# A change to a kernel

A Trainium2 kernel in raw Bass. Each change is traced through the code before it is run; then its result is given, and at the end why.

## The inputs

From the reference program:

~~~python
D_MODEL = 1024
BATCH = 1
SEQ = 512
DEPTH = 1
N_HEADS = 16
N_KV_HEADS = 2
GROUP = N_HEADS // N_KV_HEADS
HEAD_DIM = 64
WINDOW = 128
BLOCK = 128
ATTN_SCALE = 1.0 / math.sqrt(HEAD_DIM)
NEG_INF = -1e30
POOL_WINDOWS = (2, 4, 8, 16)
N_POOL_GROUPS = len(POOL_WINDOWS)
POOL_GROUP = 128
POOL_W = N_POOL_GROUPS * POOL_GROUP
Q_W = N_HEADS * HEAD_DIM
KV_W = N_KV_HEADS * HEAD_DIM
IN_W = Q_W + 2 * KV_W + POOL_W + 2 * D_MODEL
SPLITS = (Q_W, Q_W + KV_W, Q_W + 2 * KV_W, Q_W + 2 * KV_W + POOL_W, Q_W + 2 * KV_W + POOL_W + D_MODEL)
PEER_HEADS = 8
N_KEYS = 128
N_EXPERTS = N_KEYS * N_KEYS
D_KEY = 256
D_HALF = D_KEY // 2
PEER_TOPK = 16
PEER_CHUNK = 128
EPS = 1e-5
MIX_WIDTH = D_MODEL
ATTN_WIDTH = MIX_WIDTH // 2
ATTN_HEADS = ATTN_WIDTH // HEAD_DIM
SGU_WIDTH = MIX_WIDTH - ATTN_WIDTH
SGU_GROUP_DIM = 64
SGU_GROUPS = SGU_WIDTH // SGU_GROUP_DIM
SGU_CHUNK = 128
DILATED_PATTERNS = ((128, 1), (512, 4), (2048, 16))
BLOCK_Q = 128
ROPE_THETA = 500000.0
def setup_inputs(seed=0):
    out = dict(first_inputs(seed))
    for name, value in second_inputs(seed + 1).items():
        if name != "x":
            out[name + "_2"] = value
    return out
def setup_inputs(seed=0):
    import zlib
    import numpy as np
    out = dict(_drawn_inputs(seed))
    spreads = {}
    factors = {'attn_sinks': 5.386, 'sgu_ln_gain_2': 6.123, 'sgu_ln_bias_2': 33.727}
    for name, (base, spread) in spreads.items():
        noise = np.random.default_rng([zlib.crc32(name.encode()), seed]).standard_normal(out[name].shape)
        drawn = base * np.exp(spread * noise) if base else spread * noise
        out[name] = __import__('jax').numpy.asarray(drawn.astype(out[name].dtype))
    for name, factor in factors.items():
        out[name] = (out[name] * factor).astype(out[name].dtype)
    return out
~~~

## The kernel

This version passes the check below. Parts that the changes do not touch are left out, as marked.

~~~python
from contextlib import ExitStack
import numpy as np
import concourse.bass as bass
from concourse import mybir
BF16, F32, F32R, I32, U32 = mybir.dt.bfloat16, mybir.dt.float32, mybir.dt.float32r, mybir.dt.int32, mybir.dt.uint32
ALU, ACT, AX = mybir.AluOpType, mybir.ActivationFunctionType, mybir.AxisListType
P = 128
SEQ, D = 512, 1024
TILES = SEQ // P
CHUNKS = D // P
ITEM = 2048
RING, LEAD = 4, 3
HEADS, KV_HEADS, DH = 16, 2, 64
Q_W, KV_W, POOL_W = HEADS * DH, KV_HEADS * DH, 512
# ... lines 15 to 25 left out
GROUPS = KEYS // J
# ... lines 27 to 32 left out
EARLY = 23
SPILLED = EARLY - AHEAD
# ... lines 35 to 39 left out
HEADS2, W2 = 8, 512
EPS2, LN_EPS = 1e-6, 1e-5
# ... lines 42 to 45 left out
def value_order():
    late, spilled = list(range(EARLY, GROUPS)), list(range(SPILLED))
    order = list(range(SPILLED, EARLY))
# ... lines 49 to 62 left out
    at, out = 0, {}
# ... lines 64 to 77 left out
class Ledger:
# ... lines 79 to 90 left out
    def up(self, name, *event, by=1):
        self.count[name] = self.count.get(name, 0) + by
        if event:
            self.mark(name, *event)
        return self.sem(name), by
    def mark(self, name, *event):
        assert event not in self.marks, event
        self.marks[event] = (name, self.count.get(name, 0))
    def at(self, *event):
        if self.known is None:
            return None, 0
        name, value = self.known[event]
        return self.sem(name), value
    def now(self, name):
        return self.sem(name), self.count.get(name, 0)
class Queue:
    def __init__(self, engine):
        self.do, self.seen = engine, {}
    def wait_ge(self, sem, value):
        if sem is not None and self.seen.get(id(sem), 0) < value:
            self.seen[id(sem)] = value
            self.do.wait_ge(sem, value)
# ... lines 113 to 118 left out
def build(nc, t, out):
# ... lines 120 to 122 left out
    with ExitStack() as ctx:
        led = Ledger(lambda name: ctx.enter_context(nc.semaphore(name)))
        up, at, mark, now = led.up, led.at, led.mark, led.now
# ... lines 126 to 136 left out
        stats = fixed("stats", [64])
        newton = fixed("newton", [3, 4])
# ... lines 139 to 143 left out
        xt = [h.rearrange("p n c t -> p c n t") for h in (xt_high, xt_low)]
# ... lines 145 to 167 left out
        items = [w_all[n] for n in range(WEIGHTS_BEFORE_PEER)]
# ... lines 169 to 182 left out
        NORM_AT = area_size // 32 * 32 - 12288
        usual_buffers = norm_buffers("tile", NORM_AT)
# ... lines 185 to 201 left out
        gate = [place(f"gate_{n}", 76288 + n * 2048, [SEQ])[:, :] for n in range(4)]
# ... lines 203 to 262 left out
        v2 = place("v2", 16384, [TILES, W2])
# ... lines 264 to 271 left out
        o2 = place("o2", 0, [TILES, W2])
        w_sp = place("w_sp", 73728, [8, P])
        square_v = [place(f"square_v_{n}", 82048 + n * 1024, [W2 // 2]).bitcast(BF16)[:, :] for n in range(2)]
        y2 = [place(f"y2_{n}", 8192 + n * 4096, [D])[:, :] for n in range(2)]
        ff = (place("ff_high", 0, [FF_PARTS[0], SEQ], F32R), place("ff_low", 24576, [FF_PARTS[0], SEQ], F32R))
        down = place("down", 49152, [TILES, D])
        act_g = [place(f"act_g_{n}", 65536 + n * 2048, [SEQ])[:, :] for n in range(4)]
        units = [(blk, g, four) for blk in range(TILES) for g in range(KV_HEADS) for four in range(2)]
# ... lines 280 to 290 stand in the diff
        row_steps, gelu_group = [], None
        for k in range(GROUPS):
            long = k + AHEAD < GROUPS and ORDER[k + AHEAD] >= EARLY
            seen = (row_steps[-1] if k else ROWS_EARLY) + (ROWS_LONG_GROUP if long else ROWS_GROUP)
            if gelu_group is None:
                seen = min(seen, PAIRS)
            row_steps.append(min(seen, ROWS_OF_TILE))
            if seen == PAIRS and gelu_group is None:
# ... lines 299 to 301 left out
        class Norm:
            def __init__(self, tag, src, width, eps, gain, chunk0, ready, buffers, on_scalar=False, after=(),
                         dst_after=(), order=range(TILES), follows=None, stat=0, iterated=False):
                self.tag, self.src, self.width, self.eps, self.gain, self.chunk0 = tag, src, width, eps, gain, chunk0
                self.ready, (self.normed, self.squared), self.on_scalar = ready, buffers, on_scalar
# ... lines 307 to 312 stand in the diff
                n = self.order.index(tile)
                if n >= 2:
                    return "turned", self.tag, self.order[n - 2], self.width // 512 - 1
                if self.follows:
                    return "turned", self.follows.tag, self.follows.order[TILES - 2 + n], self.follows.width // 512 - 1
            def stats(self, kind, tile):
                c = self.stat + 4 * ("squares", "variance", "inverse").index(kind) + tile
                return stats[:, c:c + 1]
            def where(self, tile, half):
                c0 = self.chunk0 + half * 4
                return slice(None), tile, slice(c0, c0 + 4)
            def done(self, tile):
                return ("xt_low", self.tag, tile, self.width // 512 - 1)
        mix_norm = Norm("mix", lambda n: resid[:, n, :], D, EPS1, "g_mix", 0, lambda n: ("x_in", n), usual_buffers)
        ffn_norm = Norm("ffn", lambda n: resid[:, n, :], D, EPS1, "g_ffn", 0, lambda n: ("mixed", n, 1), usual_buffers,
                        after=(("merged_low", CHUNKS - 1),))
        end_norm = Norm("end", lambda n: resid[:, n, :], D, EPS1, None, 0, lambda n: ("peered", n), final_buffers,
                        on_scalar=True, after=(("weight_low", GROUPS - 1),))
# ... lines 331 to 342 stand in the diff
                        on_scalar=True)
        def tensor_program(pe):
            T = pe.do
            freed = [None] * 8
            rings = {"all": [0, 8, 0], "attn": [0, 6, 0], "fill": [6, 2, 0], "out": [0, 6, 0], "hidden": [6, 2, 0]}
            taken = [0]
            def claim(ring, job, freed_by):
                first, size, n = rings[ring]
                rings[ring][2] += 1
                b = first + n % size
                if freed[b]:
                    pe.wait_ge(*at(*freed[b]))
                freed[b] = freed_by
                led.homes[job] = b
                return banks[b]
            def mm3(o, l, r, first, last):
                T.matmul(o, l[0], r[0], start=first, stop=False)
                T.matmul(o, l[0], r[1], start=False, stop=False)
                return T.matmul(o, l[1], r[0], start=False, stop=last)
            def take():
                n = taken[0]
                taken[0] += 1
                return n, (high_items[n % RING], low_items[n % RING])
            def wait_item(n):
                pe.wait_ge(*at("item_low", n))
            def turn_norm(norm, tile, ring="all"):
                s = norm.buffer(tile)
                pe.wait_ge(*at("normed", norm.tag, tile))
                pe.wait_ge(*at("small_in"))
                for half in range(norm.width // 512):
                    bank = claim(ring, ("turned", norm.tag, tile, half), ("gained", norm.tag, tile, half))
                    for c in range(4):
                        f = (half * 4 + c) * P
                        done = T.transpose(bank[:, c * P:(c + 1) * P], s[:, f:f + P], ident)
                    done.then_inc(*up("banks_filled", "turned", norm.tag, tile, half))
            def feature_steps(kind, x, ready, count, ring):
                k = x[0].shape[1]
                for pair in range(count // 2):
                    n, w = take()
                    wait_item(n)
                    for e in range(2):
# ... lines 384 to 391 left out
                        done.then_inc(*up("banks_filled", kind, c))
# ... lines 393 to 398 left out
            def products(bank, kk, chunks, x, tile, w, k_items):
                for c in range(chunks[kk]):
                    first, last = kk == 0 and c == 0, kk == k_items - 1 and c == chunks[kk] - 1
                    done = mm3(bank, [of_tile(h, 4 * kk + c, tile) for h in x],
                               [h[:, c * 512:(c + 1) * 512] for h in w], first, last)
                return done
            def token_major(job, x, k_items, ready, freed_by, k_last=4):
                chunks = [4] * (k_items - 1) + [k_last]
                outs = [claim("all", (*job, tile), freed_by(tile)) for tile in range(TILES)]
                for kk in range(k_items):
                    n, w = take()
                    wait_item(n)
                    for tile in range(TILES):
                        for c in range(chunks[kk]):
                            pe.wait_ge(*at(*ready(4 * kk + c, tile)))
                        done = products(outs[tile], kk, chunks, x, tile, w, k_items)
                        if kk == k_items - 1:
                            done.then_inc(*up("banks_filled", *job, tile))
                        elif tile == TILES - 1:
                            done.then_inc(*up("items_used", "item_used", n))
                    if kk == k_items - 1:
                        mark("banks_filled", "item_used", n)
            def token_major_by_tile(job, x, k_items, ready, freed_by, steps, turn_stage, k_last=4):
                chunks = [4] * (k_items - 1) + [k_last]
                held = [take() for _ in range(k_items)]
                steps = list(steps)
                for tile in range(TILES):
                    bank = claim("all", (*job, tile), freed_by(tile))
                    for kk, (n, w) in enumerate(held):
                        wait_item(n)
                        for c in range(chunks[kk]):
                            pe.wait_ge(*at(*ready(4 * kk + c, tile)))
                        done = products(bank, kk, chunks, x, tile, w, k_items)
                        if tile == TILES - 1 and kk < k_items - 1:
                            done.then_inc(*up("items_used", "item_used", n))
                    done.then_inc(*up("banks_filled", *job, tile))
# ... lines 435 to 496 left out
            fill, filled = feature_steps("pool", xt, ready, 4, "fill"), 0
# ... lines 498 to 518 left out
            for pair in range(4):
                for kind in ("ga", "gp"):
                    n, w = take()
                    wait_item(n)
                    for e in range(2):
# ... lines 524 to 529 left out
                        done.then_inc(*up("banks_filled", kind, c))
# ... lines 531 to 574 left out
            held = {}
# ... lines 576 to 595 left out
            def turn_choices(tile):
# ... lines 597 to 605 left out
                done.then_inc(*up("banks_filled", "pair", tile))
# ... lines 607 to 635 left out
            for k in range(GROUPS - 1):
                pair = [take() for _ in range(2)]
                pe.wait_ge(*at("weight_low", k))
                for e, (n, v) in enumerate(pair):
# ... lines 640 to 643 left out
                    done.then_inc(*up("items_used", "item_used", n))
# ... lines 645 to 651 left out
            pair = [take() for _ in range(2)]
# ... lines 653 to 659 left out
                    done.then_inc(*up("banks_filled", "value", tile, half))
# ... lines 661 to 670 left out
            def token_major_all(job, made):
                token_major(job, xt, 2, by_tile_ready(pre_norm), lambda tile: (made, *job[1:], tile))
            token_major_all(("v_gate",), "v_gate_made")
            token_major_all(("u_gate",), "u_made")
            token_major_all(("qk", 0), "qk_made")
            for g in range(8):
                bank = claim("all", ("spatial", g), ("gated", g))
                pe.wait_ge(*at("v_normed", TILES - 1))
                pe.wait_ge(*at("causal"))
                T.matmul(bank[:, 0:256], w_sp[:, g, :], v_gate[:, :, g * DH:(g + 1) * DH], start=True,
# ... lines 681 to 690 stand in the diff
                    pe.wait_ge(*at("rotated", tile))
                    for c in range(4):
# ... lines 693 to 700 stand in the diff
                for par in range(2):
                    rows = slice(par * DH, (par + 1) * DH)
                    bank = claim("attn", ("score2", u, par), ("masked2", u, par))
# ... lines 704 to 717 left out
            def values2(u):
# ... lines 719 to 721 left out
                for par in range(2):
                    head = 2 * cc + par
                    for kb in range(tile + 1):
                        pe.wait_ge(*at("v2_made", kb))
                        done = T.matmul(bank[:, par * DH:(par + 1) * DH], prob2[u % 2][:, par, kb * P:(kb + 1) * P],
                                        v2[:, kb, head * DH:(head + 1) * DH], start=kb == 0, stop=kb == tile)
                done.then_inc(*up("banks_filled", "o2_product", u))
            held = [take() for _ in range(4)]
# ... lines 730 to 736 stand in the diff
                    for c in range(4):
                        done = mm3(y2_banks[half], [of_tile(h, 4 + c, tile) for h in xt],
                                   [h[:, c * 512:(c + 1) * 512] for h in w], c == 0, False)
                    if tile == BACKWARD[-1]:
# ... lines 741 to 747 stand in the diff
                        done = mm3(y2_banks[half], [of_tile(h, c, tile) for h in xt],
                                   [h[:, c * 512:(c + 1) * 512] for h in w], False, c == 3)
# ... lines 750 to 755 stand in the diff
                if 0 <= s - 3 < len(units2):
                    values2(s - 3)
# ... lines 758 to 773 stand in the diff
                        pe.wait_ge(*at(*ff_norm.done(BACKWARD[-1])))
                        for e in range(2):
                            c = 2 * pair + e
                            bank = claim("all", (kind + "_product", part, c), (kind, part, c))
                            for k in range(CHUNKS):
                                done = mm3(bank, [h[:, k * 256 + e * P:k * 256 + (e + 1) * P] for h in w],
                                           [h[:, k] for h in xt], k == 0, k == CHUNKS - 1)
                            done.then_inc(*up("banks_filled", kind + "_product", part, c))
# ... lines 782 to 791 left out
        def scalar_program(act):
# ... lines 793 to 797 left out
            def split_next():
                n = splits[0]
                splits[0] += 1
                if n >= len(items):
                    return
                act.wait_ge(*at("item_in", n))
                A.activation(high_items[n % RING][:, :], raw_items[n % RING][:, :], ACT.Copy).then_inc(
                    *up("item_high", "item_high", n))
            def norm_square(norm, tile):
# ... lines 807 to 810 left out
                A.activation(norm.squared[0][:, 0:norm.width], norm.src(tile), ACT.Square,
                             accum_out=norm.stats("squares", tile)).then_inc(
                    *up("norm_squares", "squares", norm.tag, tile))
            def norm_root(norm, tile):
                act.wait_ge(*at("variance", norm.tag, tile))
# ... lines 816 to 822 stand in the diff
                    act.wait_ge(*at(*norm.freed_by(tile)))
                A.activation(norm.buffer(tile)[:, 0:norm.width], norm.src(tile), ACT.Copy,
                             scale=norm.stats("inverse", tile)).then_inc(*up("normed", "normed", norm.tag, tile))
            def norm_high(norm, tile):
                for half in range(norm.width // 512):
                    where = norm.where(tile, half)
                    act.wait_ge(*at("gained", norm.tag, tile, half))
                    A.activation(xt_high[where], xt_gained[where], ACT.Copy).then_inc(
                        *up("xt_high", "xt_high", norm.tag, tile, half))
# ... lines 832 to 902 left out
            for pair in range(4):
                for kind, bias in (("ga", "b_ga"), ("gp", "b_gp")):
                    for e in range(2):
# ... lines 906 to 909 left out
                        if s >= 4:
                            act.wait_ge(*at(*(("merged_low", 2 * (pair - 1) + e) if kind == "ga" else
                                              ("gate_summed", 2 * (pair - 1) + e))))
                        A.activation(gate[s % 4], bank, ACT.Sigmoid, bias=column(bias, c)).then_inc(
                            *up("sigmoids", "sigmoid", kind, c))
                    split_next()
                for e in range(2):
# ... lines 917 to 919 left out
                    A.activation(merged[0][:, c, :], gate[e], ACT.Copy).then_inc(*up("merged_high", "merged_high", c))
# ... lines 921 to 979 left out
                bank = filled("pair", tile)
# ... lines 981 to 1027 left out
            def load_gates(k):
                if k < GROUPS:
                    g = ORDER[k]
                    act.wait_ge(*at("gates_out", GATE_CHUNKS - 2))
                    act.wait_ge(*at("gates_out", GATE_CHUNKS - 1))
                    if k >= 2:
                        act.wait_ge(*at("gated_hidden", k - 2))
                    A.dma_start(gate_in[k % 2], gates[:, :, g * J:(g + 1) * J, :].rearrange("c i j t -> i c (j t)")).then_inc(
                        *up(f"gates_in_{k % 2}", "gates_in", k, by=16))
            def weigh_high(k):
                if k < GROUPS:
                    load_gates(k + 2)
                    act.wait_ge(*at("gated_hidden", k))
                    if k >= 2:
                        act.wait_ge(*at("weight_used", k - 2))
                    else:
# ... lines 1044 to 1053 stand in the diff
                for k, tile in step:
                    if k == 0:
                        norm_square(end_norm, tile)
                    if k == 1:
                        norm_root(end_norm, tile)
                    if k == 3:
                        norm_scale(pre_norm, tile)
# ... lines 1061 to 1095 left out
            act.wait_ge(*at(*pre_norm.done(TILES - 1)))
# ... lines 1097 to 1113 left out
            for which in range(2):
                split_next()
                split_next()
# ... lines 1117 to 1142 stand in the diff
                act.wait_ge(*at("maximum2", u))
                for par in range(2):
                    A.activation(s[:, par, 0:n], s[:, par, 0:n], ACT.Exp, bias=st[:, 0, par:par + 1],
# ... lines 1146 to 1154 left out
            for s in range(STEPS2):
                if 0 <= s - 1 < len(units2):
# ... lines 1157 to 1163 stand in the diff
                        norm_scale(ff_norm, tile)
                    if s == COPIED[r]:
                        for half in range(2):
                            bank = filled("y2", half, tile)
                            if r >= 2:
                                act.wait_ge(*at("mixed2", BACKWARD[r - 2]))
                            A.activation(y2[r % 2][:, half * 512:(half + 1) * 512], bank, ACT.Copy).then_inc(
                                *up("y2_made", "y2_made", tile, half))
                        norm_square(post_norm, tile)
                    if s == TURNED[r]:
# ... lines 1174 to 1181 stand in the diff
            def out_step(step):
                for k, tile in step:
                    if k == 0:
                        norm_square(out_norm, tile)
                    if k == 1:
                        norm_root(out_norm, tile)
            ending = turns(3, TILES, 2)
            for part, chunks in enumerate(FF_PARTS):
                first = sum(FF_PARTS[:part])
                for pair in range(chunks // 2):
                    for e in range(2):
# ... lines 1193 to 1199 left out
                        A.activation(act_g[(first + c) % 4], bank, ACT.Silu).then_inc(*up("silus", "silu", part, c))
# ... lines 1201 to 1224 left out
        def vector_program(dve):
# ... lines 1226 to 1230 left out
            def split_next():
                n = splits[0]
                splits[0] += 1
                if n >= len(items):
                    return
                if n not in alone:
                    dve.wait_ge(*at("item_high", n))
                    V.tensor_tensor(low_items[n % RING][:, :], raw_items[n % RING][:, :],
                                    high_items[n % RING][:, :].bitcast(F32), ALU.subtract).then_inc(
                        *up("low_dve", "item_low", n))
            def norm_variance(norm, tile):
                V.tensor_scalar(norm.stats("variance", tile), norm.stats("squares", tile), 1.0 / norm.width, norm.eps,
                                ALU.mult, ALU.add).then_inc(*up("norm_stats", "variance", norm.tag, tile))
            def iterate_inverse(sums, width, eps, inverse, after, *event):
                n = sums.shape[1]
                var, y, a = newton[:, 0, 0:n], newton[:, 1, 0:n], newton[:, 2, 0:n]
                dve.wait_ge(*now(after))
                V.tensor_scalar(var, sums, 1.0 / width, eps, ALU.mult, ALU.add).then_inc(*up("newton"))
                dve.wait_ge(*now("newton"))
                V.tensor_scalar(a.bitcast(I32), var.bitcast(I32), 1, None, ALU.arith_shift_right).then_inc(*up("newton"))
                dve.wait_ge(*now("newton"))
                V.tensor_scalar(y.bitcast(I32), a.bitcast(I32), -1.0, float(0x5f3759df), ALU.mult, ALU.add).then_inc(
                    *up("newton"))
                V.tensor_scalar(var, var, -0.5, None, ALU.mult).then_inc(*up("newton"))
                for step in range(3):
                    dve.wait_ge(*now("newton"))
                    if n == 1:
                        V.scalar_tensor_tensor(out=a, in0=y, scalar=var, in1=y, op0=ALU.mult, op1=ALU.mult).then_inc(
                            *up("newton"))
                    else:
                        V.tensor_tensor(a, y, y, ALU.mult).then_inc(*up("newton"))
                        dve.wait_ge(*now("newton"))
                        V.tensor_tensor(a, a, var, ALU.mult).then_inc(*up("newton"))
                    dve.wait_ge(*now("newton"))
                    last = step == 2
                    V.scalar_tensor_tensor(out=inverse if last else y, in0=a, scalar=1.5, in1=y, op0=ALU.add,
                                           op1=ALU.mult).then_inc(*up("newton", *(event if last else ())))
            def norm_square(norm, tile):
                if norm.on_scalar:
                    dve.wait_ge(*at("squares", norm.tag, tile))
                else:
# ... lines 1272 to 1274 left out
                    dve.wait_ge(*now("norm_stats"))
                    V.tensor_tensor_reduce(out=norm.squared[1][:, 0:norm.width], in0=norm.src(tile),
# ... lines 1277 to 1286 stand in the diff
                V.reciprocal(norm.stats("inverse", tile), norm.stats("variance", tile)).then_inc(
                    *up("norm_stats", "inverse", norm.tag, tile))
            def norm_gain(norm, tile):
                for half in range(norm.width // 512):
                    bank = filled("turned", norm.tag, tile, half)
                    for event in norm.dst_after:
                        dve.wait_ge(*at(*event))
                    c0 = col[norm.gain].start + norm.chunk0 + half * 4
                    V.tensor_tensor(xt_gained[norm.where(tile, half)], bank.rearrange("p (c t) -> p c t", c=4),
                                    columns[:, c0:c0 + 4].unsqueeze(2).to_broadcast([P, 4, P]), ALU.mult).then_inc(
                        *up("gained", "gained", norm.tag, tile, half))
# ... lines 1298 to 1381 left out
            for g in range(4):
                p, reach, src = padded[g], 1, padded[g]
                dve.wait_ge(*at("pool_made", g))
                for k in range(g + 1):
# ... lines 1386 to 1388 left out
                    V.tensor_tensor(dst[:, lo:], src[:, lo:], src[:, lo - reach:PAD + SEQ - reach], ALU.add).then_inc(
# ... lines 1390 to 1504 left out
            for n, tile in enumerate(CHOICE):
# ... lines 1506 to 1530 left out
                for which, place_, dst in ((0, a_h, first), (1, b_h, second)):
# ... lines 1532 to 1545 left out
                    if n >= 2:
                        dve.wait_ge(*at("pair", CHOICE[n - 1]))
# ... lines 1548 to 1611 left out
            def between_step(step):
                for k, tile in step:
                    if k == 0:
                        norm_square(end_norm, tile)
                    if k == 1:
                        norm_inverse(end_norm, tile)
                        r = resid[:, tile, :]
                        dve.wait_ge(*now("norm_stats"))
                        dve.wait_ge(*at("g_final_in"))
                        V.scalar_tensor_tensor(out=r, in0=r, scalar=end_norm.stats("inverse", tile), in1=g_final[:, :],
                                               op0=ALU.mult, op1=ALU.mult).then_inc(*up("ended", "ended", tile))
                    if k == 2:
                        norm_square(pre_norm, tile)
                    if k == 3:
                        norm_inverse(pre_norm, tile)
                    if k == 4:
# ... lines 1628 to 1634 stand in the diff
            for k, g in enumerate(ORDER):
                weigh(k + 1)
                before = rows[0]
# ... lines 1638 to 1699 left out
            V.tensor_scalar(v_mean, v_mean, -1.0 / W2, None, ALU.mult).then_inc(*up("centred"))
            for n in range(TILES):
# ... lines 1702 to 1705 left out
                V.tensor_tensor_reduce(out=square_v[n % 2], in0=v, in1=v, scale=1.0, scalar=0.0, op0=ALU.mult,
                                       op1=ALU.add, accum_out=stats[:, n:n + 1]).then_inc(*up("centred"))
# ... lines 1708 to 1710 left out
            for n in range(TILES):
# ... lines 1712 to 1717 left out
                V.tensor_tensor(v, v, ln_rows[:, W2:2 * W2], ALU.add).then_inc(*up("v_normed", "v_normed", n))
            split_next()
            split_next()
            for g in range(8):
                u = u_gate[:, :, g * DH:(g + 1) * DH]
                dve.wait_ge(*at("u_made", TILES - 1))
                V.scalar_tensor_tensor(out=u, in0=filled("spatial", g)[:, 0:256].rearrange("p (n f) -> p n f", n=TILES),
                                       scalar=column("b_spatial", g), in1=u, op0=ALU.add, op1=ALU.mult).then_inc(
# ... lines 1726 to 1731 stand in the diff
                x = qk[:, :, tile, :].rearrange("p w (h f) -> p w h f", h=HEADS2)
                x1, x2 = x[:, :, :, 0:ROT_HALF], x[:, :, :, ROT_HALF:2 * ROT_HALF]
# ... lines 1734 to 1740 left out
                for k, (y, z) in enumerate(((x1, cs), (x2, sn), (x2, cs), (x1, sn))):
                    V.tensor_tensor(r[k], y, z, ALU.mult).then_inc(*up("rotations"))
# ... lines 1743 to 1752 stand in the diff
                s, st = score2[u % 3], stat2[u % 4]
                dve.wait_ge(*at("masks_in"))
# ... lines 1755 to 1777 left out
            def scale_values2(u):
# ... lines 1779 to 1781 left out
                V.tensor_tensor(o2[:, tile, cc * P:(cc + 1) * P].rearrange("p (h f) -> p h f", h=2),
                                filled("o2_product", u)[:, 0:P].rearrange("p (h f) -> p h f", h=2),
                                stat2[u % 4][:, 2, :].unsqueeze(2).to_broadcast([P, 2, DH]), ALU.mult).then_inc(
# ... lines 1785 to 1791 stand in the diff
                V.scalar_tensor_tensor(out=y, in0=y, scalar=norm.stats("inverse", tile), in1=gain[:, :], op0=ALU.mult,
                                       op1=ALU.mult).then_inc(*up(event))
                dve.wait_ge(*now(event))
                V.tensor_tensor(r, r, y, ALU.add).then_inc(*up(event, event, tile))
            for s in range(STEPS2):
                if 0 <= s - 2 < len(units2):
                    probabilities2(s - 2)
                if s < len(units2):
# ... lines 1800 to 1818 stand in the diff
                        norm_square(out_norm, tile)
                    if k == 1:
                        add_normed(out_norm, tile, g_pf, "g_pf_in", "mixed3")
            ending = turns(3, TILES, 2)
            for part, chunks in enumerate(FF_PARTS):
                first = sum(FF_PARTS[:part])
                for pair in range(chunks // 2):
                    split_next()
                    for e in range(2):
# ... lines 1828 to 1831 left out
                        dve.wait_ge(*at("silu", part, c))
# ... lines 1833 to 1853 left out
        def pool_program(pool):
            G = pool.do
            splits = [0]
            def split_next():
                n = splits[0]
                splits[0] += 1
                if n >= len(items):
                    return
                if n in alone:
                    pool.wait_ge(*at("item_high", n))
                    G.tensor_tensor(low_items[n % RING][:, :], raw_items[n % RING][:, :],
                                    high_items[n % RING][:, :].bitcast(F32), ALU.subtract).then_inc(
                        *up("low_pool", "item_low", n))
            def norm_low(norm, tile):
                for half in range(norm.width // 512):
                    where = norm.where(tile, half)
                    pool.wait_ge(*at("xt_high", norm.tag, tile, half))
                    G.tensor_tensor(xt_low[where], xt_gained[where], xt_high[where].bitcast(F32), ALU.subtract).then_inc(
                        *up("xt_low", "xt_low", norm.tag, tile, half))
# ... lines 1873 to 1882 left out
            for pair in range(4):
                split_next()
                split_next()
                for e in range(2):
                    c = 2 * pair + e
                    pool.wait_ge(*at("merged_high", c))
                    G.tensor_tensor(merged[1][:, c, :], gate[e], merged[0][:, c, :].bitcast(F32), ALU.subtract).then_inc(
# ... lines 1890 to 1950 left out
            for step in turns(6, TILES, 2):
                for k, tile in step:
                    if k == 5:
                        norm_low(pre_norm, tile)
            split_next()
            split_next()
# ... lines 1957 to 1966 stand in the diff
                        norm_low(attn_norm, tile)
            while splits[0] < len(items):
                split_next()
        def sync_program(sp):
# ... lines 1971 to 1974 left out
            for n in range(len(items)):
                if n >= RING:
                    sp.wait_ge(*at("item_used", n - RING))
                S.dma_start(raw_items[n % RING][:, :], items[n]).then_inc(*up(f"item_in_{n % RING}", "item_in", n, by=16))
# ... lines 1979 to 1993 left out
        def _(e):
            sync_program(Queue(nc.sync))
        @block.scalar
        def _(e):
            scalar_program(Queue(nc.scalar))
        @block.vector
        def _(e):
            vector_program(Queue(nc.vector))
        @block.gpsimd
        def _(e):
            pool_program(Queue(nc.gpsimd))
        @block.tensor
        def _(e):
            tensor_program(Queue(nc.tensor))
WEIGHTS_BEFORE_PEER = 4 + 1 + 4 + 2 + 12 + 4 + 8
def column_items(w, c0, c1, k=CHUNKS):
    return [w[:, c:c + 256].reshape(k, P, 256).transpose(1, 0, 2).reshape(P, k * 256) for c in range(c0, c1, 256)]
def row_items(w, c0, c1):
    out = []
    for c in range(c0, c1, 512):
        for r in range(0, w.shape[0], 4 * P):
            x = w[r:r + 4 * P, c:c + 512]
            out.append(x.reshape(-1, P, 512).transpose(1, 0, 2).reshape(P, -1))
    return out
def lay_out(i):
# ... lines 2019 to 2024 left out
    items = column_items(w_in[:, q_order], 0, Q_W)
    items.append(np.concatenate([w_in[:, c:c + KV_W].reshape(CHUNKS, P, KV_W).transpose(1, 0, 2).reshape(P, -1)
                                 for c in (k0, v0)], axis=1))
    items += column_items(w_in, p0, ga0)
    items += column_items(i["w_attn_up"][0][q_order], 0, D)
    ga, gp, up = column_items(w_in, ga0, gp0), column_items(w_in, gp0, gp0 + D), column_items(i["w_pool_up"][0], 0, D, 4)
    for c in range(4):
        items += [ga[c], gp[c], up[c]]
    items += row_items(i["w_o"][0], 0, D)
    items += column_items(i["w_query"][0], 0, 2048)
# ... lines 2035 to 2041 stand in the diff
        for c in range(at // 2, (at + chunks) // 2):
            items += [gate[c], up[c]]
        items += row_items(i["w_down_2"][0][at * P:(at + chunks) * P], 0, D)
        at += chunks
    weights = np.zeros((len(items), P, ITEM), np.float32)
    for n, x in enumerate(items):
# ... lines 2048 to 2097 left out
~~~

## The check

Each version is built for the chip and then run in the instruction-level simulator with its race detector on. The run must end, and the outputs must be finite and agree with the reference within bounds. A version can fail by a data race, a semaphore race, a deadlock, NaN or inf, wrong values, a read of memory that it has not written, or a refusal by the build. The simulator fills memory that was never written with NaN and refuses most reads of bytes that still belong to an earlier tile. The race detector takes semaphore waits and drains, with what follows from them, as order. Queue order serves between TensorE's matmuls and transposes, except in the row-tile case below; on another engine it does not order a compute instruction's write after an earlier compute instruction's read, whatever the distance. It also counts as data races, when nothing orders them, two engines on one PSUM bank and 32-partition quadrant, reads included; two matmuls from different row tiles of one tiling mode into one bank and quadrant; and two Pool instructions in which different Q7 cores both read or both write the same 16 partitions, the cores being counted from each operand's start partition. A wait on an engine's compute instruction covers its earlier compute instructions. Most reads of SBUF or PSUM bytes last written under another tensor's name are refused, padding included.

## Change 1, to the kernel above

~~~diff
--- before.py
+++ after.py
@@ -280,11 +280,12 @@
         BACKWARD = list(reversed(range(TILES)))
         units2 = [(tile, c) for tile in BACKWARD for c in range(4)]
         NORMED, TURNED, PROJECTED, COPIED, ADDED, SCALED, HALVED = (
-            [4 * r + s for r in range(TILES)] for s in (7, 8, 9, 10, 11, 12, 15))
+            [4 * r + s for r in range(TILES)] for s in (7, 8, 9, 10, 12, 14, 15))
         STEPS2 = HALVED[-1] + 1
+        V_STEPS, GATE_STEPS = (0, 0, 0, 1), (4, 5, 6, 7)
         early = [(g, j) for g in range(EARLY) for j in range(J)]
         n_before = CAND_BANKS * TILES
-        hots_early, last_early = early[n_before:-6], early[-6:]
+        hots_early, last_early = early[n_before:-8], early[-8:]
         hot_steps = len(hots_early) * CHUNKS - 2 * CHUNKS
         def rows_by_quad(quad):
             return (quad + 1) * ROWS_EARLY // QUADS
@@ -307,6 +308,8 @@
                 self.after, self.dst_after = after, dst_after
                 self.order, self.follows, self.stat = list(order), follows, stat
                 self.iterated = iterated
+            def iterates(self, tile):
+                return self.iterated and tile != self.order[-1]
             def buffer(self, tile):
                 return self.normed[self.order.index(tile) % 2]
             def freed_by(self, tile):
@@ -331,12 +334,12 @@
         pre_norm = Norm("pre", lambda n: resid[:, n, :], D, EPS2, "g_pre_mix", 0, lambda n: ("ended", n),
                         final_buffers)
         gate_norm = Norm("gate", lambda n: u_gate[:, n, :], W2, EPS2, "g_out", 4, lambda n: ("gated", 7),
-                         usual_buffers, dst_after=(("projected",),), order=BACKWARD, stat=16, iterated=True)
+                         usual_buffers, dst_after=(("projected",),), order=BACKWARD, stat=16)
         attn_norm = Norm("attn", lambda n: o2[:, n, :], W2, EPS2, "g_out", 0,
                          lambda n: ("o2", 4 * BACKWARD.index(n) + 3), attn_buffers, dst_after=(("projected",),),
                          order=BACKWARD, stat=28, iterated=True)
         post_norm = Norm("post", lambda n: y2[BACKWARD.index(n) % 2], D, EPS2, None, 0, lambda n: ("y2_made", n, 1),
-                         usual_buffers, on_scalar=True, stat=40, iterated=True)
+                         usual_buffers, on_scalar=True, order=BACKWARD, stat=40, iterated=True)
         ff_norm = Norm("ff", lambda n: resid[:, n, :], D, EPS2, "g_pre_ffn", 0, lambda n: ("mixed2", n), usual_buffers,
                        order=BACKWARD, follows=gate_norm, stat=52, iterated=True)
         out_norm = Norm("out", lambda n: down[:, n, :], D, EPS2, None, 0, lambda n: ("down_made", 1, n, 1), usual_buffers,
@@ -681,10 +684,21 @@
                          stop=True).then_inc(*up("banks_filled", "spatial", g))
             mark("banks_filled", "gates_mixed")
             token_major_all(("qk", 1), "qk_made")
-            token_major_all(("v2",), "v2_made")
-            mark("banks_filled", "projected")
-            turn_norm(gate_norm, BACKWARD[0])
-            turn_norm(gate_norm, BACKWARD[1])
+            v_held = [take() for _ in range(2)]
+            def project_values(tile):
+                bank = claim("fill", ("v2", tile), ("v2_made", tile))
+                pe.wait_ge(*at(*pre_norm.done(tile)))
+                for kk, (n, w) in enumerate(v_held):
+                    wait_item(n)
+                    done = products(bank, kk, [4, 4], xt, tile, w, 2)
+                    if tile == TILES - 1 and kk == 0:
+                        done.then_inc(*up("items_used", "item_used", n))
+                done.then_inc(*up("banks_filled", "v2", tile))
+                if tile == TILES - 1:
+                    mark("banks_filled", "item_used", n)
+                    mark("banks_filled", "projected")
+            project_values(0)
+            project_values(1)
             for which in range(2):
                 for tile in range(TILES):
                     bank = claim("all", ("qk_t", which, tile), ("qk_turned", which, tile))
@@ -693,8 +707,6 @@
                         done = T.transpose(bank[:, c * P:(c + 1) * P], qk[:, which, tile, c * P:(c + 1) * P], ident)
                     done.then_inc(*up("banks_filled", "qk_t", which, tile))
             mark("banks_filled", "qk_all_turned")
-            turn_norm(gate_norm, BACKWARD[2])
-            turn_norm(gate_norm, BACKWARD[3])
             def scores2(u):
                 tile, c = units2[u]
                 n = (tile + 1) * P
@@ -730,7 +742,7 @@
             y2_banks = [None, None]
             def project_gating(tile):
                 for half in range(2):
-                    n, w = held[2 * half + 1]
+                    n, w = held[half]
                     wait_item(n)
                     y2_banks[half] = claim("fill", ("y2", half, tile), ("y2_made", tile, half))
                     pe.wait_ge(*at(*gate_norm.done(tile)))
@@ -741,7 +753,7 @@
                         done.then_inc(*up("items_used", "item_used", n))
             def project_attention(tile):
                 for half in range(2):
-                    n, w = held[2 * half]
+                    n, w = held[2 + half]
                     wait_item(n)
                     pe.wait_ge(*at(*attn_norm.done(tile)))
                     for c in range(4):
@@ -750,6 +762,26 @@
                     done.then_inc(*up("banks_filled", "y2", half, tile))
                     if tile == BACKWARD[-1]:
                         mark("banks_filled", "item_used", n)
+            ff_held, ff_banks = [], []
+            def feed_forward_first(last):
+                columns_ = slice(0, P) if last else slice(P, SEQ)
+                if not last:
+                    ff_held.extend(take() for _ in range(2))
+                    for kind in ("silu", "up"):
+                        for c in range(2):
+                            ff_banks.append(claim("attn", (kind + "_product", 0, c), (kind, 0, c)))
+                pe.wait_ge(*at(*ff_norm.done(BACKWARD[-1 if last else -2])))
+                for m, bank in enumerate(ff_banks):
+                    n, w = ff_held[m // 2]
+                    wait_item(n)
+                    e = m % 2
+                    for k in range(CHUNKS):
+                        done = mm3(bank[:, columns_], [h[:, k * 256 + e * P:k * 256 + (e + 1) * P] for h in w],
+                                   [h[:, k, 0:1, :] if last else h[:, k, 1:TILES, :] for h in xt], k == 0, k == CHUNKS - 1)
+                    if last:
+                        done.then_inc(*up("banks_filled", ("silu", "up")[m // 2] + "_product", 0, e))
+                        if e == 1:
+                            mark("banks_filled", "item_used", n)
             for s in range(STEPS2):
                 if s < len(units2):
                     scores2(s)
@@ -758,16 +790,28 @@
                 if 0 <= s - 2 < len(units2):
                     turn_probabilities2(s - 2)
                 for r, tile in enumerate(BACKWARD):
+                    if s == V_STEPS[r] and r >= 2:
+                        project_values(r)
+                    if s == GATE_STEPS[r]:
+                        turn_norm(gate_norm, tile, "fill")
                     if s == HALVED[r]:
                         turn_norm(ff_norm, tile, "fill")
                     if s == PROJECTED[r]:
                         project_attention(tile)
-                    if s == TURNED[r]:
+                    if s == NORMED[-1] and r == TILES - 1:
+                        project_gating(tile)
+                    if s == TURNED[r] and r < TILES - 1:
                         turn_norm(attn_norm, tile, "fill")
                         project_gating(tile)
+                    if s == TURNED[r] and r == TILES - 1:
+                        turn_norm(attn_norm, tile, "attn")
+                    if s == HALVED[-2] and r == TILES - 1:
+                        feed_forward_first(False)
             mark("banks_filled", "ff_normed")
             for part, chunks in enumerate(FF_PARTS):
-                for pair in range(chunks // 2):
+                if part == 0:
+                    feed_forward_first(True)
+                for pair in range(0 if part else 1, chunks // 2):
                     for kind in ("silu", "up"):
                         n, w = take()
                         wait_item(n)
@@ -816,7 +860,7 @@
                 A.activation(norm.stats("variance", tile), norm.stats("variance", tile), ACT.Sqrt).then_inc(
                     *up("norm_roots", "root", norm.tag, tile))
             def norm_scale(norm, tile):
-                if not norm.iterated:
+                if norm is not gate_norm and not norm.iterates(tile):
                     norm_root(norm, tile)
                 act.wait_ge(*at("inverse", norm.tag, tile))
                 if norm.freed_by(tile):
@@ -1044,10 +1088,11 @@
                         act.wait_ge(*at("gates", QUADS - 1))
                     A.activation(weight[k % 2][0][:, :, :], hidden[visit[ORDER[k]] % AHEAD], ACT.Copy).then_inc(
                         *up("weight_high", "weight_high", k))
-            load_gates(0)
-            load_gates(1)
             for n, (g, j) in enumerate(last_early):
-                if n == 4:
+                if n == 3:
+                    load_gates(0)
+                    load_gates(1)
+                if n == 7:
                     weigh_high(0)
                 expert_gelu(g, j)
             def between_step(step):
@@ -1117,26 +1162,18 @@
                 for tile in range(TILES):
                     A.activation(qk[:, which, tile, :], filled("qk", which, tile), ACT.Copy).then_inc(
                         *up("qk_made", "qk_made", which, tile))
-            norm_scale(gate_norm, BACKWARD[0])
-            norm_scale(gate_norm, BACKWARD[1])
-            split_next()
-            split_next()
-            for tile in range(TILES):
+            split_next()
+            def copy_values(tile):
                 A.activation(v2[:, tile, :], filled("v2", tile), ACT.Copy).then_inc(*up("v2_made", "v2_made", tile))
-            norm_high(gate_norm, BACKWARD[0])
-            norm_scale(gate_norm, BACKWARD[2])
-            norm_high(gate_norm, BACKWARD[1])
-            norm_scale(gate_norm, BACKWARD[3])
+            copy_values(0)
+            copy_values(1)
             for which, dst in ((0, q2t), (1, k2t)):
                 for tile in range(TILES):
                     A.activation(dst[:, :, tile * P:(tile + 1) * P],
                                  filled("qk_t", which, tile).rearrange("p (c t) -> p c t", c=4), ACT.Copy).then_inc(
                         *up("qk_turned", "qk_turned", which, tile))
-            norm_high(gate_norm, BACKWARD[2])
-            norm_high(gate_norm, BACKWARD[3])
             act.wait_ge(*at("gates_mixed"))
             A.dma_start(g_pm[:, :], g_pm_src).then_inc(*up("g_pm_in", "g_pm_in", by=16))
-            split_next()
             def exponents2(u):
                 n = (units2[u][0] + 1) * P
                 s, st = score2[u % 3], stat2[u % 4]
@@ -1157,7 +1194,21 @@
                     exponents2(s - 1)
                 if 0 <= s - 2 < len(units2):
                     copy_probabilities2(s - 2)
+                if s == 3:
+                    split_next()
+                    split_next()
+                if s == PROJECTED[-1]:
+                    split_next()
+                    split_next()
                 for r, tile in enumerate(BACKWARD):
+                    if s == ADDED[r] and not post_norm.iterates(tile):
+                        norm_root(post_norm, tile)
+                    if s == V_STEPS[r] and r >= 2:
+                        copy_values(r)
+                    if s == GATE_STEPS[r]:
+                        norm_high(gate_norm, tile)
+                    if s == GATE_STEPS[r] - 1:
+                        norm_scale(gate_norm, tile)
                     if s == HALVED[r]:
                         norm_high(ff_norm, tile)
                     if s == SCALED[r]:
@@ -1174,8 +1225,7 @@
                         norm_high(attn_norm, tile)
                     if s == NORMED[r]:
                         norm_scale(attn_norm, tile)
-            for _ in range(3):
-                split_next()
+            split_next()
             act.wait_ge(*at("ff_normed"))
             act.wait_ge(*at(*ff_norm.done(BACKWARD[-1])))
             A.dma_start(g_pf[:, :], g_pf_src).then_inc(*up("g_pf_in", "g_pf_in", by=16))
@@ -1277,10 +1327,10 @@
                                            in1=norm.src(tile), scale=1.0, scalar=0.0, op0=ALU.mult, op1=ALU.add,
                                            accum_out=norm.stats("squares", tile)).then_inc(*up("norm_stats"))
                     dve.wait_ge(*now("norm_stats"))
-                if norm.iterated:
+                if norm.iterates(tile):
                     iterate_inverse(norm.stats("squares", tile), norm.width, norm.eps,
                                     norm.stats("inverse", tile), "norm_stats", "inverse", norm.tag, tile)
-                else:
+                elif norm is not gate_norm:
                     norm_variance(norm, tile)
             def norm_inverse(norm, tile):
                 dve.wait_ge(*at("root", norm.tag, tile))
@@ -1628,7 +1678,7 @@
                         norm_gain(pre_norm, tile)
             between = turns(6, TILES, 2)
             for n, (g, j) in enumerate(last_early):
-                if n == 4:
+                if n == 7:
                     weigh(0)
                 if j % 2 == 1:
                     split_next()
@@ -1726,6 +1776,9 @@
                     *up("gated", "gated", g))
             for tile in BACKWARD:
                 norm_square(gate_norm, tile)
+            iterate_inverse(stats[:, 16:20], W2, EPS2, stats[:, 24:28], "norm_stats")
+            for tile in BACKWARD:
+                mark("newton", "inverse", "gate", tile)
             split_next()
             split_next()
             for tile in range(TILES):
@@ -1743,10 +1796,6 @@
                 dve.wait_ge(*now("rotations"))
                 V.tensor_tensor(x1, r[0], r[1], ALU.subtract).then_inc(*up("rotations"))
                 V.tensor_tensor(x2, r[2], r[3], ALU.add).then_inc(*up("rotations", "rotated", tile))
-            split_next()
-            split_next()
-            for tile in BACKWARD:
-                norm_gain(gate_norm, tile)
             split_next()
             def maximum2(u):
                 n = (units2[u][0] + 1) * P
@@ -1785,7 +1834,7 @@
                     *up("o2", "o2", u))
             def add_normed(norm, tile, gain, gain_in, event):
                 y, r = norm.src(tile), resid[:, tile, :]
-                if not norm.iterated:
+                if not norm.iterates(tile):
                     norm_inverse(norm, tile)
                 dve.wait_ge(*at("inverse", norm.tag, tile))
                 dve.wait_ge(*at(gain_in))
@@ -1800,19 +1849,31 @@
                     maximum2(s)
                 if 0 <= s - 3 < len(units2):
                     scale_values2(s - 3)
+                if s == 3:
+                    split_next()
+                    split_next()
+                if s == PROJECTED[-1]:
+                    split_next()
+                    split_next()
                 for r, tile in enumerate(BACKWARD):
+                    if s == GATE_STEPS[r]:
+                        norm_gain(gate_norm, tile)
                     if s == HALVED[r]:
                         norm_gain(ff_norm, tile)
                     if s == ADDED[r]:
                         norm_square(post_norm, tile)
                         add_normed(post_norm, tile, g_pm, "g_pm_in", "mixed2")
+                    if s == ADDED[r] + 1:
                         norm_square(ff_norm, tile)
+                        if not ff_norm.iterates(tile):
+                            norm_inverse(ff_norm, tile)
                     if s == TURNED[r]:
                         norm_gain(attn_norm, tile)
                     if s == NORMED[r]:
                         norm_square(attn_norm, tile)
-            for _ in range(3):
-                split_next()
+                        if not attn_norm.iterates(tile):
+                            norm_inverse(attn_norm, tile)
+            split_next()
             def out_step(step):
                 for k, tile in step:
                     if k == 0:
@@ -1957,10 +2018,10 @@
             pool.wait_ge(*at("spatial_in"))
             G.affine_select(out=w_sp[:, :, :], in_=w_sp[:, :, :], compare_op=ALU.is_ge, fill=0.0, base=0,
                             pattern=[[0, 8], [1, P]], channel_multiplier=-1).then_inc(*up("causal", "causal"))
-            for tile in BACKWARD:
-                norm_low(gate_norm, tile)
             for s in range(STEPS2):
                 for r, tile in enumerate(BACKWARD):
+                    if s == GATE_STEPS[r]:
+                        norm_low(gate_norm, tile)
                     if s == HALVED[r]:
                         norm_low(ff_norm, tile)
                     if s == TURNED[r]:
@@ -2035,7 +2096,8 @@
     assert len(items) == WEIGHTS_BEFORE_PEER
     in_2 = row_items(i["w_in_2"][0], 0, 5 * W2)
     items += in_2[8:10] + in_2[6:8] + in_2[0:6]
-    items += row_items(i["w_out_2"][0], 0, D)
+    out_2 = row_items(i["w_out_2"][0], 0, D)
+    items += out_2[1::2] + out_2[0::2]
     gate, up = column_items(i["w_gate_2"][0], 0, FF), column_items(i["w_up_2"][0], 0, FF)
     at = 0
     for chunks in FF_PARTS:
~~~

### Trace

1. The hunks in order.
 - Schedule: ADDED becomes 12,16,20,24; SCALED 14,18,22,26; HALVED stays 15,19,23,27, so STEPS2 = 28. V_STEPS and GATE_STEPS are new. `last_early` grows from 6 to 8.
 - Norm: `iterates(tile)` excludes the last tile of the order. gate_norm loses `iterated`; post_norm gains `order=BACKWARD`.
 - PE: v2 is projected per tile on the "fill" banks 6 and 7. Gate turns move into steps 4 to 7. `held` indices change. `feed_forward_first` uses four "attn" banks. The last attention turn takes the "attn" ring.
 - ACT: gates load later; the v2 copies of tiles 2 and 3, gate scales and highs move into the steps; splits are rearranged.
 - DVE: one four-wide Newton for the gate; gate gains move; splits are rearranged.
 - Pool: gate lows move into the steps.
 - Host: the w_out_2 items are reordered.

2. Weight order. `row_items` emits c0r0, c0r1, c1r0, c1r1. `out_2[1::2] + out_2[0::2]` gives c0r1, c1r1, c0r0, c1r0. Gating multiplies chunks 4+c, rows 512 up, from `held[half]`: r1 of the right column half. Attention takes `held[2 + half]`: r0. Both match.

3. Item ring. Number the items V=0,1; gating=2,3; attention=4,5; first ff pair=6,7. Slot n%4 is refilled after `item_used` n-4. In the old code ACT had to reach 5 before the steps, and could not take 6 until step 21 freed item 2. The three splits removed or kept there are therefore 3,4,5, and the later three 6,7,8. New ACT: one split (3), two at s=3 (4,5), two at s=21 (6,7), one after (8). DVE: two kept (1,2), one (3), then the same. Totals agree, six for ACT from item 3 on.

4. Can a split wait for a later PE step? Items 4,5 need 0,1 used. `project_values(3)` at s=1 increments for kk=0 and marks the second at its end, before s=3. Items 6,7 need 2,3 used. `project_gating(0)` runs at s=19 through `s == NORMED[-1] and r == TILES - 1`, and its `tile == BACKWARD[-1]` branch increments. Item 8 needs 4, marked by `project_attention(0)` at s=21. No cycle.
 One gap: Pool subtracts the items in `alone`, whose definition is left out, and it reaches its final `while` only after s=27. Were 6 or 7 in that set, `wait_item` at s=23 would hold PE before the turn at s=27. The printed lines do not show it.

5. Fill banks. The claims alternate: v2 0,1; the eight "all" turns of q and k; v2 2 (s=0), 3 (s=1); gate turns at s=4..7; at s=8 one attention turn and two y2 banks. The y2 pair stays open from gating to attention. For r=0 that is s=8 to 9, with no fill claim between. For r=3 it is s=19 to 21; the turn at s=20 goes to "attn", so the pair survives. At s=19 the ff turn of tile 2 comes first (r=1), then gating waits for its gains, which DVE makes at s=19. At s=23 the ff turn of tile 1 waits for `y2_made` of tile 0, from ACT at s=22. The q/k turns wait for `v2_made` 0 and 1, and ACT runs `copy_values(0)` and `(1)` before its q/k copies.

6. xt. Gate gains overwrite chunks 4 to 7; do v2 products still read them? `dst_after=(("projected",),)` holds the gain until the mark after tile 3, at s=1. Each v2 product waits for `pre_norm.done(tile)`, the last low half. v2 tiles 2 and 3 are copied at s=0 and s=1, before `values2(0)` at s=3, which also waits for `v2_made`.

7. Gate Newton. Squares are columns 16 to 19, inverses 24 to 27, and `newton` is [3,4], so n=4 fits. With n=4 the `tensor_tensor` branch runs; each dependent step has `dve.wait_ge(*now("newton"))`. The Trainium skill says on VectorE that its DRAIN does not make a same-engine read-after-write safe; these waits do. `mark("newton", "inverse", "gate", tile)` supplies the four events that `norm_scale` awaits, and it skips `norm_root` for the gate, as no variance is made. A later Newton rewrites `var`, but the last Newton instruction reads only `a` and `y`; the last reader of `var` was awaited.

8. Last tiles by root. attn tile 0 at s=19: DVE makes variance and waits for root; ACT makes root inside `norm_scale` at s=19, then waits for inverse. post tile 0 at s=24: ACT calls `norm_root`, DVE's `add_normed` waits and takes the reciprocal. ff tile 0: DVE waits at s=25 for the root ACT makes at s=26; ACT needs nothing from DVE beyond the variance there. `order=BACKWARD` makes tile 0 the excluded one for post too, on both engines.

9. Gate pipeline. ACT scales at s=3..6, PE turns at 4..7, DVE gains at 4..7, ACT highs at 4..7, Pool lows at 4..7. At s=7 ACT first scales attn tile 3, which waits for DVE's r=0 square, before DVE's r=3 gate gain; PE's turn needs ACT at s=6 and, for its bank, DVE's gain at s=5. Consistent.
 u_gate is now read until s=6, after q2t, k2t, scores and o2 (bytes 0 to 8191, first written at s=3) are being written. Its address is left out. y2 at 8192 is first written at s=10, behind a PE bank issued after the turn of the last gate tile, so that overlay would be ordered. An overlay with o2 or the scores cannot be excluded from the printed lines.

10. feed_forward_first. At s=23 four attn banks get columns 128 to 511 from tiles 1 to 3, after `ff_norm.done(1)`, which follows tiles 3 and 2 on Pool. After the steps, columns 0 to 127 come from tile 0 after `done(0)`. Does the second `start` erase the first part? The Trainium skill's PSUM page states that `first_mm` clears the written bits of the bank, not its data, and the earlier columns are complete, so they stay. Increments come only on the last pass, so nobody reads in between; no attn or "all" claim falls between s=23 and that pass. Shapes are 384 against [3,128] and 128 against [1,128], one bank each. Item marks fall at e==1 for each item. The later loop starts at pair 1 only for part 0.
 The tile-0 gains at s=27 write other bytes than PE reads at s=23. `ff_normed` still marks the turn of ff tile 0.

11. Early experts. ACT issues both gate loads at n=3, before `weigh_high(0)` at n=7 and DVE's `weigh(0)` at n=7. With J even, the eight experts give four odd-j splits instead of three, two experts having left `hots_early`; that loop is left out, and a matching split per odd j there keeps the count. No cycle appears in the printed parts.

12. Weighing. Everything printed closes: ring counts, open PSUM pairs, events and their makers. The riskiest new access is the split-column accumulation in one bank, closed by data surviving `start` and by the single late increment. What remains open is unseen: the place of u_gate and membership of `alone`. The forecast is a pass, with a deadlock or a stale read as the remaining risks.

Verdict before the run: it passes the check (chance of passing: 73 in 100).

### Result

The version passed the check. It also gave the right result on a Trainium2 chip.

## Why change 1 passed

A near version deadlocked:

~~~text
DeadlockException: Deadlock detected!
simulate(): machine quiescent with 29 timeline(s) still parked — deadlock:
  core 0 I-17978: parked on SemWait { wait: SyncWait { sync_type: semaphore, id: 208, ant_name: Some("xt_low"), wait_mode: sem_ge_imm, wait_value: Some(38), wait_reg: None }, receive_overhead_ns: 12 }
  core 0 I-2990: parked on SemWait { wait: SyncWait { sync_type: semaphore, id: 168, ant_name: Some("gained"), wait_mode: sem_ge_imm, wait_value: Some(37), wait_reg: None }, receive_overhead_ns: 8 }
[cut]
~~~

From that version to this one:

~~~diff
--- before.py
+++ after.py
@@ -806,5 +806,5 @@
                     if s == TURNED[r] and r == TILES - 1:
                         turn_norm(attn_norm, tile, "attn")
-                    if s == COPIED[r] and r == TILES - 1:
+                    if s == HALVED[-2] and r == TILES - 1:
                         feed_forward_first(False)
             mark("banks_filled", "ff_normed")
~~~

The easiest place to break is `feed_forward_first(False)`, which waits on PE for `ff_norm.done(BACKWARD[-2])`, the low half of tile 1. That value exists only after PE has itself issued `turn_norm(ff_norm, tile, "fill")` for tile 1, at r=2, when s == HALVED[2] = 4·2+15 = 23. The line `if s == HALVED[-2] and r == TILES - 1:` gives the same step 23 at r=3, so the loop over r issues the turn first. DVE gain, ACT high and Pool low at s=23 then meet the wait.

The near version used `COPIED[r]` at r=3, 4·3+10 = 22, one step before the turn. PE then waited for work that only its own later instruction could start.

The message fits. `xt_low` 38 is 8+8+8 for mix, ffn and pre, 4 for gate, 4 for attn and 6 for ff tiles 3, 2 and 1. `gained` 37 is the first half of ff tile 1, after 36 earlier ones. The parked instructions are likely PE in that wait and ACT in `norm_high`. The rule comes from the code: an engine's queue cannot wait on a result whose producer stands behind the wait in the same queue.

The trace in hindsight. The forecast was right. Step 10 came nearest: it names step 23 and the wait on `ff_norm.done(1)`, and step 5 puts the ff turn of tile 1 at s=23, but neither says that r=2 comes before r=3 in the loop, which is what keeps PE from waiting on itself. Steps 4, 9 and 11 left open `alone`, the place of u_gate, and the early loop with J taken as even; the pass settles all three for the simulator. The correct chip run also agrees, though it shows no race detector's view.

To carry over. When work is moved earlier in an unrolled step schedule, compute for each new wait the step and the loop position where the same engine issues the instruction that begins the awaited chain, and check that it comes first.
